# A change to a kernel

A Trainium2 kernel in raw Bass. Each change is traced through the code before it is run; then its result is given, and at the end why.

## The inputs

From the reference program:

~~~python
D_MODEL = 1024
BATCH = 1
SEQ = 256
DEPTH = 1
ATT_HEADS = 8
ATT_KV_HEADS = 2
ATT_HEAD_DIM = 64
ATT_GROUP = ATT_HEADS // ATT_KV_HEADS
WINDOW = 128
ATT_BLOCK = 128
RET_HEADS = 4
RET_KEY_DIM = 128
RET_VAL_DIM = 256
RET_CHUNK = 128
D_FF = -(-8 * D_MODEL // (3 * 256)) * 256
EPS = 1e-6
ATT_Q_W = ATT_HEADS * ATT_HEAD_DIM
ATT_KV_W = ATT_KV_HEADS * ATT_HEAD_DIM
RET_QK_W = RET_HEADS * RET_KEY_DIM
RET_V_W = RET_HEADS * RET_VAL_DIM
IN_WIDTHS = (ATT_Q_W, ATT_KV_W, ATT_KV_W, RET_QK_W, RET_QK_W, RET_V_W, RET_V_W, D_MODEL, D_MODEL)
D_IN = sum(IN_WIDTHS)
CHUNK = 64
MIX_A_WIDTH = D_MODEL // 2
MIX_B_WIDTH = D_MODEL - MIX_A_WIDTH
A_GROUPS = 8
A_GROUP_DIM = MIX_A_WIDTH // A_GROUPS
A_BLOCK = 128
B_HEADS = 8
B_HEAD_DIM = MIX_B_WIDTH // B_HEADS
B_LEFT_CHUNKS = 8
B_BAND = (B_LEFT_CHUNKS + 1) * CHUNK
REL_CLIP = 128
PEER_HEADS = 8
PEER_NKEYS = 128
PEER_EXPERTS = PEER_NKEYS * PEER_NKEYS
PEER_QDIM = 256
PEER_HALF = PEER_QDIM // 2
PEER_TOPK = 16
def setup_inputs(seed=0):
    out = dict(first_inputs(seed))
    for name, value in second_inputs(seed + 1).items():
        if name != "x":
            out[name + "_2"] = value
    return out
def setup_inputs(seed=0):
    import zlib
    import numpy as np
    out = dict(_drawn_inputs(seed))
    spreads = {}
    factors = {'norm_mix': 3.041,
     'att_sinks': 9.862,
     'ret_gn_gain': 6.869,
     'norm_ffn': 3.694,
     'ln_mix_g_2': 3.991,
     'gmlp_norm_g_2': 20.04,
     'q_norm_g_2': 8.0,
     'k_norm_g_2': 8.0,
     'rel_bias_2': 22.477,
     'ln_ffn_g_2': 64.0,
     'gmlp_b_s_2': 3.485}
    for name, (base, spread) in spreads.items():
        noise = np.random.default_rng([zlib.crc32(name.encode()), seed]).standard_normal(out[name].shape)
        drawn = base * np.exp(spread * noise) if base else spread * noise
        out[name] = __import__('jax').numpy.asarray(drawn.astype(out[name].dtype))
    for name, factor in factors.items():
        out[name] = (out[name] * factor).astype(out[name].dtype)
    return out
~~~

## The kernel

This version passes the check below. Parts that the changes do not touch are left out, as marked.

~~~python
import math
from contextlib import ExitStack
import concourse.bass as bass
from concourse import mybir
def two_block_kernel(
    nc, x, x_t, gain_cols, w_in, att_sinks, w_att_o, w_ret_o, w_out, norm_ffn, w_gate, w_up, w_down,
    final_norm, ln_mix_g_2, w_in_2, gmlp_norm_g_2, gmlp_ws_t, rel_bias_2,
    w_out_2, ln_ffn_g_2, peer_w_query_2, peer_keys_t, peer_uv, out,
):
    f32, f32r, u32 = mybir.dt.float32, mybir.dt.float32r, mybir.dt.uint32
    ALU, ACT, AX = mybir.AluOpType, mybir.ActivationFunctionType, mybir.AxisListType
    ds = bass.ds
    P = 128
    S, D = x.shape[1], x.shape[2]
    TB = S // P
    KD = D // P
    EPS = 1e-6
    MASKED = -1e30
    HEADS, KV_HEADS, HD = 8, 2, 64
    GROUP = HEADS // KV_HEADS
    RH, RK, RV = 4, 128, 256
    FF = w_gate.shape[2]
    IN2 = w_in_2.shape[2]
    HALF = D // 2
# ... lines 25 to 27 left out
    CHUNK = 512
    AQ, AK, AV, RQ, RKO, RVO = 0, 512, 640, 768, 1280, 1792
# ... lines 30 to 33 left out
    RET_SCALE = RK ** -0.5
    HD_SCALE = HD ** -0.5
    C_IN, C_ATT, C_RET, C_OUT, C_FF, C_DOWN, C_IN2, C_OUT2, C_QUERY, C_END = 0, 12, 14, 16, 18, 29, 40, 45, 47, 51
# ... lines 37 to 39 left out
        at, first = 0, {}
# ... lines 41 to 44 left out
    TR = numbered(("q_att", 4), ("k_att", 1), ("ret_qk", 4), ("p_att", 6),
                  ("att", 2), ("ret", 4), ("merged", 4), ("norm2", 4), ("ff", 11), ("norm3", 4),
                  ("qk_band", 8), ("p_band", 6), ("mixed", 4), ("norm4", 4), ("query", 8))
    SPLIT = numbered(("att", 2), ("ret", 4), ("merged", 4), ("norm2", 4), ("ff", 11), ("norm3", 4), ("mixed", 4), ("norm4", 4))
    MM = numbered(("s_att", 6), ("ret_s", 4), ("o_att", 2), ("ret_state", 2), ("ret_o", 4),
                  ("s_band", 6), ("gate", 2), ("o_band", 2), ("peer_s", 8))
    RS = numbered(("norm1", 1), ("ret", 1), ("norm2", 2), ("final", 2), ("band", 1), ("gate", 1), ("norm4", 2))
    NORM = numbered(("norm2", 1), ("norm3", 1), ("norm4", 1))
    QUERY_BANKS = [1, 0, 1, 1]
    QUERY_FREED = [C_QUERY // 2 + 1, C_QUERY // 2 + 2, C_QUERY // 2 + 2, C_QUERY // 2 + 3]
    SCORE_JOBS = [(0, 0, 4), (0, 4, 4), (1, 0, 2), (1, 2, 2), (1, 4, 2), (1, 6, 2)]
    G_RET, G_BS, G_Q, G_K, G_MIX, G_COLS = 0, 8, 16, 17, 18, 26
    SC_MIX, SC_AQ, SC_FFN, SC_FINAL, SC_IN2, SC_PEER, SC_COLS = 0, 2, 4, 6, 8, 10, 12
    SCALES = numbered(("norm1", 1), ("norm2", 2), ("final", 1), ("norm4", 2))
    RING = 8
    ROWS = PEER_HEADS * TOPK
    ctx = ExitStack()
    with ctx:
        def sb(name, shape, dt=f32):
            return ctx.enter_context(nc.sbuf_tensor(name, shape, dt))
        def sem(name):
            return ctx.enter_context(nc.semaphore(name))
        RAW, BIG, ARENA = 4 * 2048, TB * IN1, 12288
        AT_RAW = 0
        AT_BIG = AT_RAW + RAW
        AT_ARENA = AT_BIG + BIG
        AT_SPARE = AT_ARENA + ARENA
        SLAB = AT_SPARE + 2 * D
        slab_at = nc.sbuf_base + (-nc.sbuf_base) % 32
        ctx.enter_context(nc.sbuf_tensor("slab", [P, SLAB], f32))
        def at(name, offset, shape, dt=f32):
# ... lines 76 to 84 left out
        proj2 = at("proj2", AT_BIG, [P, TB, IN2])
        ffn_row = at("ffn_row", AT_BIG + 2048, [P, D])
        mix2_row = at("mix2_row", AT_BIG + 3072, [P, D])
        rel_toep = at("rel_toep", AT_BIG + TB * IN2, [P, HEADS, 256])
# ... lines 89 to 92 left out
        probs_of = [at("probs0", AT_ARENA, [P, HEADS, P])[:], at("probs1", AT_ARENA + 1024, [P, HEADS, 2 * P])[:]]
        probs_t = at("probs_t", AT_ARENA + 3072, [P, 24, P])
# ... lines 95 to 103 left out
        kT2 = at("kT2", AT_ARENA + 8192, [HD, HEADS, S])
        sq = at("sq", AT_ARENA + 10240, [P, D])
# ... lines 106 to 110 left out
        gains = sb("gains", [P, G_COLS])
        scales = sb("scales", [P, SC_COLS])
# ... lines 113 to 122 left out
        ws_t = at("ws_t", AT_SPARE + 1024, [P, 8, P])
# ... lines 124 to 133 left out
        den = sb("den", [P, TB, HEADS])
# ... lines 135 to 161 left out
        gemm = [ctx.enter_context(nc.psum_tensor(f"gemm{i}", [P, CHUNK], f32)) for i in range(4)]
        trb = [ctx.enter_context(nc.psum_tensor(f"trb{i}", [P, CHUNK], f32)) for i in range(2)]
        mmb = [ctx.enter_context(nc.psum_tensor(f"mmb{i}", [P, CHUNK], f32)) for i in range(2)]
# ... lines 165 to 167 left out
        xt_landed, w_first = [sem("xt_landed0"), sem("xt_landed1")], sem("w_first")
        xt_hi, xt_split, scale_ready, ws_masked = sem("xt_hi"), sem("xt_split"), sem("scale_ready"), sem("ws_masked")
        w_landed = [[sem(f"w_landed{p}{h}") for h in range(2)] for p in range(2)]
        hi_ready, lo_ready = sem("hi_ready"), sem("lo_ready")
        w_used = sem("w_used")
        g_filled = [sem("g_filled0"), sem("g_filled1")]
        g_free = [sem(f"g_free{i}") for i in range(4)]
        tr_hi = sem("tr_hi")
        tr_filled = sem("tr_filled")
        tr_out = [sem("tr_out0"), sem("tr_out1")]
        mm_filled = sem("mm_filled")
        mm_out = [sem("mm_out0"), sem("mm_out1")]
        consts_made, decay_made, decay_masked = sem("consts_made"), sem("decay_made"), sem("decay_masked")
        var_ready, sd_ready = sem("var_ready"), sem("sd_ready")
        normed = sem("normed")
        squared = sem("squared")
        final_ready = sem("final_ready")
        max_ready, exp_done, probs_ready = sem("max_ready"), sem("exp_done"), sem("probs_ready")
# ... lines 186 to 192 stand in the diff
        row_landed = [sem(f"row_landed{i}") for i in range(RING)]
        keys_landed = sem("keys_landed")
        soft_ready, gelu_done, wgt_done, diag_ready = sem("soft_ready"), sem("gelu_done"), sem("wgt_done"), sem("diag_ready")
        out_ready, stored = sem("out_ready"), sem("stored")
        dve_held = sem("dve_held")
        dve_step, pool_step = sem("dve_step"), sem("pool_step")
        class Steps:
            def __init__(self, engine, own):
                self.engine, self.own, self.n = engine, own, 0
            def put(self, ins):
                ins.then_inc(self.own, 1)
                self.n = self.n + 1
            def settle(self):
                self.engine.wait_ge(self.own, self.n)
            def link(self, ins):
                self.put(ins)
                self.settle()
# ... lines 210 to 220 left out
        IN2_COLS = [D, D + CHUNK, 2 * D, HALF, 0]
        @block.sync
        def _(sp):
# ... lines 224 to 244 left out
            def load_ff(c, par, at):
                for half in range(2):
                    half_free(c, half)
                    dst = raw[:, par, half, :].rearrange("p (k n) -> p k n", k=KD // 2)
# ... lines 249 to 288 left out
        def _(pool):
# ... lines 290 to 311 left out
            pool.wait_ge(tr_filled, TR["merged"] + 4)
            pool.dma_start(ws_t[:], gmlp_ws_t).then_inc(aux_landed, 16)
            pool.dma_start(ffn_row[:], norm_ffn[0].partition_broadcast(P)).then_inc(ffn_landed, 16)
            pool.dma_start(rel_toep[:], bass.AP(tensor=rel_dram, offset=P, ap=[[1, P], [512, HEADS], [1, 256]])).then_inc(late_landed, 16)
            for dst, src in ((final_row, final_norm), (mix2_row, ln_mix_g_2[0]), (gate_row, gmlp_norm_g_2[0]), (peer_row, ln_ffn_g_2[0])):
                pool.dma_start(dst[:], src.partition_broadcast(P)).then_inc(late_landed, 16)
            def remainders(c, quarters):
                for q in quarters:
                    pool.wait_ge(hi_ready, 4 * c + q + 1)
# ... lines 321 to 330 stand in the diff
                for k in range(TOPK):
                    pool.wait_ge(row_free, n * TOPK + k + 1)
                    if n == 0 and k == 6:
                        pool.wait_ge(lo_ready, 4 * (C_QUERY + 3))
                    nc.gpsimd.indirect_dma_start(
                        out=uv_ring[k % RING][:], out_offset=None, in_=peer_uv,
# ... lines 337 to 339 left out
        def _(act):
# ... lines 341 to 353 left out
            def hi_at(c, **kw):
                hi(c - 1, c % 2, landed(c), **kw)
            def squares(b, half):
                cols = slice(half * CHUNK, (half + 1) * CHUNK)
                nc.scalar.activation(junk[:, 4 + 2 * b + half, :], x_sb[:, b, cols], ACT.Square, scale=D ** -0.5,
                                     accum_out=ss[:, 2 * b + half:2 * b + half + 1]).then_inc(squared, 1)
            def scale_of(at):
                return lambda b: scales[:, at + b:at + b + 1]
            def scaled(name, n):
                act.wait_ge(scale_ready, SCALES[name] + n)
            def residual_in(c, b):
                act.wait_ge(g_free[2 * (c % 2) + b], c // 2 + 1)
            def root_of(name, b):
                act.wait_ge(var_ready, RS[name] + b + 1)
                nc.scalar.activation(sd[:, b:b + 1], var[:, b:b + 1], ACT.Sqrt).then_inc(sd_ready, 1)
            def root(name, width):
                act.wait_ge(var_ready, RS[name] + 1)
                nc.scalar.activation(sd[:, 0:width], var[:, 0:width], ACT.Sqrt).then_inc(sd_ready, 1)
# ... lines 372 to 374 left out
            def chunk_out(c, par, dst, func=ACT.Copy, scale=1.0, width=CHUNK):
                for b in range(TB):
                    tile_out(c, par, b, dst(b), func, scale(b), width)
            def softmax_exp(first, b):
                act.wait_ge(max_ready, first + b + 1)
                for h in range(HEADS):
                    nc.scalar.activation(probs_of[b][:, h, :], probs_of[b][:, h, :], ACT.Exp, bias=neg_mx[:, b, h:h + 1],
                                         accum_out=den[:, b, h:h + 1]).then_inc(exp_done, 1)
            def tr_out_copy(n, dst, rows=P, scale=1.0, tiles=4):
                act.wait_ge(tr_filled, n + 1)
                nc.scalar.activation(dst, trb[n % 2][0:rows, :].rearrange("p (k t) -> p k t", k=tiles), ACT.Copy, scale=scale).then_inc(tr_out[n % 2], 1)
            def mm_out_copy(n, dst):
                act.wait_ge(mm_filled, n + 1)
                nc.scalar.activation(dst, mmb[n % 2][:], ACT.Copy).then_inc(mm_out[n % 2], 1)
            def hi_columns(name, jobs=range(4), dst=hT[0], gain=None):
                for n in jobs:
                    half, b = job_of(name, n)
                    t = TR[name] + n
                    act.wait_ge(tr_filled, t + 1)
                    if gain is None:
                        nc.scalar.activation(dst[:, 4 * half:4 * half + 4, b * P:(b + 1) * P],
                                             trb[t % 2][:].rearrange("p (k t) -> p k t", k=4), ACT.Copy).then_inc(tr_hi, 1)
                    else:
                        for k in range(4):
                            ins = nc.scalar.activation(dst[:, 4 * half + k, b * P:(b + 1) * P], trb[t % 2][:, k * P:(k + 1) * P], ACT.Copy,
                                                       scale=gains[:, gain + 4 * half + k:gain + 4 * half + k + 1])
                        ins.then_inc(tr_hi, 1)
            def norm_behind(name, c):
# ... lines 403 to 415 stand in the diff
                    act.wait_ge(xt_landed[q], 16)
                for k in (2 * q, 2 * q + 1):
                    nc.scalar.activation(hT[0][:, k, :], xT[:, k, :], ACT.Copy, scale=gains[:, G_MIX + k:G_MIX + k + 1]).then_inc(xt_hi, 1)
                hi(None, 0, landed(0), quarters=(q,))
            for b in range(TB):
                act.wait_ge(x_landed[b], 16)
                for half in range(2):
                    squares(b, half)
            root("norm1", TB)
            hi_at(1, n=512)
            scaled("norm1", 1)
            chunk_out(0, 0, lambda b: proj[:, b, AQ:AQ + CHUNK], scale=scale_of(SC_AQ))
            act.wait_ge(consts_made, 5)
            for h in range(RH):
                nc.scalar.activation(decay_q[:, h, :], q_pos[:], ACT.Exp, scale=log_decay[h])
                nc.scalar.activation(decay_k[:, h:h + 1], k_age[:], ACT.Exp, scale=log_decay[h])
                nc.scalar.activation(decay_t[:, h, :], age[:], ACT.Exp, scale=log_decay[h]).then_inc(decay_made, 1)
# ... lines 433 to 486 left out
            def ff_gate(c, par):
                for b in range(TB):
                    act.wait_ge(g_filled[b], c + 1)
                    nc.scalar.activation(ff_silu[:, par, b, :], gemm[2 * par + b][:, 0:256], ACT.Silu,
                                         scale=scales[:, SC_FFN + b:SC_FFN + b + 1]).then_inc(ff_silu_ready, 1)
# ... lines 492 to 512 left out
            for n in range(2, 4):
                hi_at(C_DOWN + n, n=512)
            with act.Fori(0, 3) as i:
                for j in range(2):
                    hi(i * 2 + (C_DOWN + 3 + j), (C_DOWN + 4 + j) % 2, i * 16 + landed(C_DOWN + 4 + j), n=512)
            hi_at(C_DOWN + 10, n=512)
            def squares_of(b, half, at, ready, count):
                act.wait_ge(ready, count)
                nc.scalar.activation(junk[:, at + 2 * b + half, :], x_sb[:, b, half * CHUNK:(half + 1) * CHUNK], ACT.Square,
                                     scale=D ** -0.5, accum_out=ss[:, at + 2 * b + half:at + 2 * b + half + 1]).then_inc(squared, 1)
# ... lines 523 to 567 stand in the diff
            for b in range(TB):
                residual_in(C_OUT2, b)
                squares(b, 0)
            norm_behind("norm4", C_OUT2 + 1)
            def queries_out(n, b):
                scaled("norm4", b + 1)
                tile_out(C_QUERY + n, QUERY_BANKS[n], b, qp[:, n % 2, b, :], scale=scales[:, SC_PEER + b:SC_PEER + b + 1])
            def query_columns(n, b):
                tr_out_copy(TR["query"] + 2 * n + b, qpT[:, n % 2, :, b * P:(b + 1) * P])
            def scores_out(n, b):
                at = b * PEER_HEADS + 2 * n
                mm_out_copy(MM["peer_s"] + 2 * n + b, peer_sc[:, at:at + 2, :].rearrange("p n k -> p (n k)"))
            def best_exp(n, par):
# ... lines 581 to 590 stand in the diff
            hi_at(C_QUERY + 2, quarters=(0, 1))
            best_exp(0, 0)
            hi_at(C_QUERY + 2, quarters=(2, 3))
            nc.scalar.preload_act_table(ACT.Gelu_apprx_tanh)
            for step in (queries_out, query_columns, scores_out):
                for b in range(TB):
                    step(1, b)
            def weigh(n, par, b, exp_next=True, after={}):
                act.wait_ge(soft_ready, n + 1)
                for k in range(TOPK):
# ... lines 601 to 603 left out
                    nc.scalar.activation(hid_g[par][:, k:k + 1], hid[par][:, k:k + 1], ACT.Gelu_apprx_tanh,
                                         scale=scales[:, SC_PEER + b:SC_PEER + b + 1]).then_inc(gelu_done, 1)
                    act.wait_ge(gelu_done, n * TOPK + (k + 1))
                    nc.scalar.activation(wgt[par][:, k:k + 1], hid_g[par][:, k:k + 1], ACT.Copy, scale=g_soft[par][:, k:k + 1]).then_inc(wgt_done, 1)
# ... lines 608 to 628 left out
        def _(dve):
# ... lines 630 to 636 left out
            def lo_at(c, **kw):
                lo(c - 1, c % 2, **kw)
            def lo_columns(name, jobs=range(4), gain=None):
                for n in jobs:
                    half, b = job_of(name, n)
                    t = TR[name] + n
                    dve.wait_ge(tr_hi, SPLIT[name] + n + 1)
                    if gain is None:
                        V.tensor_tensor(hT[1][:, 4 * half:4 * half + 4, b * P:(b + 1) * P], trb[t % 2][:].rearrange("p (k t) -> p k t", k=4),
                                        hT[0][:, 4 * half:4 * half + 4, b * P:(b + 1) * P].bitcast(f32), ALU.subtract).then_inc(tr_out[t % 2], 1)
                    else:
                        for k in range(4):
                            g = gain + 4 * half + k
                            ins = V.scalar_tensor_tensor(out=hT[1][:, 4 * half + k, b * P:(b + 1) * P], in0=trb[t % 2][:, k * P:(k + 1) * P],
                                                         scalar=gains[:, g:g + 1], in1=hT[0][:, 4 * half + k, b * P:(b + 1) * P].bitcast(f32),
                                                         op0=ALU.mult, op1=ALU.subtract)
                        ins.then_inc(tr_out[t % 2], 1)
# ... lines 654 to 675 left out
            def variance(name, b):
                dve.wait_ge(squared, SQUARES[name] + (3 if b == 0 else 4))
                V.tensor_scalar(var[:, b:b + 1], ss[:, 2 * b:2 * b + 1], ss[:, 2 * b + 1:2 * b + 2], EPS, ALU.add, ALU.add).then_inc(var_ready, 1)
# ... lines 679 to 707 left out
            def finish_softmax():
                for b in range(TB):
                    w = (b + 1) * P
                    V.tensor_tensor(probs_of[b], probs_of[b], den[:, b, :].unsqueeze(2).to_broadcast([P, HEADS, w]),
                                    ALU.mult).then_inc(probs_ready, 1)
# ... lines 713 to 834 left out
            def residual(c, n, tiles=range(TB), scale=None):
                p = c % 2
                for b in tiles:
                    dve.wait_ge(g_filled[b], c + 1)
                    xs = x_sb[:, b, n * CHUNK:(n + 1) * CHUNK]
                    if scale is None:
                        ins = V.tensor_tensor(xs, gemm[2 * p + b][:], xs, ALU.add)
                    else:
                        ins = V.scalar_tensor_tensor(out=xs, in0=xs, scalar=scales[:, scale + b:scale + b + 1], in1=gemm[2 * p + b][:], op0=ALU.mult, op1=ALU.add)
                    ins.then_inc(g_free[2 * p + b], 1)
            def norm_behind(name, c, row, at, scale=None):
                dve.wait_ge(g_free[2 * (1 - c % 2)], (c - 1) // 2 + 1)
                gained(0, 0, row)
                residual(c, 1, (0,), scale)
                dve.wait_ge(g_free[2 * (c % 2)], c // 2 + 1)
                gained(0, 1, row)
# ... lines 851 to 866 stand in the diff
            norm_behind("norm2", C_OUT + 1, ffn_row, SC_FFN)
            def ff_up(c, par):
                for b in range(TB):
                    dve.wait_ge(ff_silu_ready, (c - C_FF) * 2 + (b + 1))
                    V.scalar_tensor_tensor(out=ff_rows[:, par, b, :], in0=gemm[2 * par + b][:, 256:512], scalar=scales[:, SC_FFN + b:SC_FFN + b + 1],
                                           in1=ff_silu[:, par, b, :], op0=ALU.mult, op1=ALU.mult).then_inc(g_free[2 * par + b], 1)
            def ff_lo(f, par):
                p = (TR["ff"] + par) % 2
# ... lines 875 to 899 left out
            V.memset(ws_t[64:P, :, 0:64], 0.0).then_inc(ws_masked, 1)
            def down_in(b):
                dve.wait_ge(g_filled[b], C_IN2)
                for n in range(2):
                    xs = x_sb[:, b, n * CHUNK:(n + 1) * CHUNK]
                    V.tensor_tensor(xs, gemm[2 * n + b][:], xs, ALU.add).then_inc(g_free[2 * n + b], len([c for c in range(C_DOWN, C_IN2) if c % 2 == n]))
                for n in range(2):
                    dve.wait_ge(g_free[2 * n + b], (C_IN2 - 2 + n) // 2 + 1)
                    gained(b, n, mix2_row)
            def times_gain(b):
                for n in range(2):
# ... lines 911 to 918 stand in the diff
            dve.wait_ge(squared, SQUARES["final"] + 4)
# ... lines 920 to 927 stand in the diff
            me.link(V.tensor_tensor(s2, s2, first, ALU.mult))
# ... lines 929 to 935 stand in the diff
                    dve.wait_ge(g_free[2 * n + b], (C_IN2 + n) // 2 + 1)
            for b in range(TB):
                qk = proj2[:, b, D:2 * D]
                me.link(V.tensor_tensor(sq[:], qk, qk, ALU.mult))
                me.link(V.tensor_reduce(ss[:, 16 * b:16 * b + 16], sq[:].rearrange("p (h d) -> p h d", d=HD), axis=AX.X, op=ALU.add))
            V.tensor_scalar(var[:, 0:32], ss[:, 0:32], 1.0 / HD, EPS, ALU.mult, ALU.add).then_inc(var_ready, 1)
            inverse_root(0, 32, RS["band"])
# ... lines 943 to 990 stand in the diff
            norm_behind("norm4", C_OUT2 + 1, peer_row, SC_PEER, SC_FINAL)
            lo_at(C_QUERY + 1, quarters=(0,))
            dve.sem_inc(row_free, RING)
            def top16(values, rest, top, ix):
                me.settle()
                dve.sem_inc(dve_held, 1)
                me.put(V.max(top[:, 0:8], values))
                me.settle()
                dve.sem_inc(dve_held, 1)
                me.put(V.max_index(ix[:, 0:8], top[:, 0:8], values))
                me.put(V.match_replace(rest, top[:, 0:8], values, -3.0e38))
# ... lines 1002 to 1083 left out
        def _(pe):
# ... lines 1085 to 1088 left out
            def mm_bank(n):
                if n >= 2:
                    pe.wait_ge(mm_out[n % 2], n // 2)
                return mmb[n % 2]
            def tr_ready(n):
                pe.wait_ge(tr_out[n % 2], n // 2 + 1)
            def mm_ready(n):
                pe.wait_ge(mm_out[n % 2], n // 2 + 1)
            def turn(n, sources, rows=P):
                bank = tr_bank(n)
                for i, src in enumerate(sources):
                    last = nc.tensor.transpose(bank[0:rows, i * P:i * P + src.shape[0]], src, ident[0:src.shape[0], 0:src.shape[0]])
                last.then_inc(tr_filled, 1)
# ... lines 1102 to 1127 left out
            def product_at(c, **kw):
                product(c, c % 2, c // 2, **kw)
            def columns(name, source, jobs):
                for n in jobs:
                    half, b = job_of(name, n)
                    rows = source(n, half, b)
                    turn(TR[name] + n, [rows[:, i * P:(i + 1) * P] for i in range(4)])
            def columns_ready(name):
                def wait(q, b):
                    if q % 2 == 0:
                        tr_ready(TR[name] + [n for n in range(4) if job_of(name, n) == (q // 2, b)][0])
                return wait
            def norm_columns(name, b):
                def rows(n, half, b):
                    pe.wait_ge(normed, 4 * NORM[name] + n + 1)
                    return xn[:, b, half * CHUNK:(half + 1) * CHUNK]
                return lambda: columns(name, rows, (2 * b, 2 * b + 1))
# ... lines 1145 to 1158 left out
            def scores(name, keys, jobs=range(6)):
                for n in jobs:
                    b, h0, hn = SCORE_JOBS[n]
                    bank, w = mm_bank(MM[name] + n), (b + 1) * P
                    for h in range(hn):
                        last = nc.tensor.matmul(bank[:, h * w:(h + 1) * w], qT[:, h0 + h, b * P:(b + 1) * P], keys(h0 + h)[:, 0:w],
                                                start=True, stop=True)
                    last.then_inc(mm_filled, 1)
# ... lines 1167 to 1183 left out
            def turn_probs(p_name, first, jobs=range(6)):
                for n in jobs:
                    b, h0, hn = SCORE_JOBS[n]
                    if n in (0, 2):
                        pe.wait_ge(probs_ready, first + b + 1)
                    turn(TR[p_name] + n, [probs_of[b][:, h0 + h, kb * P:(kb + 1) * P] for h in range(hn) for kb in range(b + 1)])
            def mix_values(p_name, o_name, values, tiles=range(TB)):
                for b in tiles:
                    for n in ((0, 1), (2, 3, 4, 5))[b]:
                        tr_ready(TR[p_name] + n)
                    bank = mm_bank(MM[o_name] + b)
                    for h in range(HEADS):
                        for kb in range(b + 1):
                            last = nc.tensor.matmul(bank[:, h * HD:(h + 1) * HD], probs_t[:, (h if b == 0 else 8 + 2 * h + kb), :],
                                                    values(kb, h), start=(kb == 0), stop=(kb == b))
                    last.then_inc(mm_filled, 1)
# ... lines 1200 to 1209 left out
            def ret_state():
# ... lines 1211 to 1213 left out
                for n in range(2):
                    bank = mm_bank(MM["ret_state"] + n)
                    for i in range(2):
                        h = 2 * n + i
                        last = nc.tensor.matmul(bank[:, i * RV:(i + 1) * RV], proj[:, 0, RKO + h * RK:RKO + (h + 1) * RK],
                                                proj[:, 0, RVO + h * RV:RVO + (h + 1) * RV], start=True, stop=True)
                    last.then_inc(mm_filled, 1)
            def ret_out(heads):
# ... lines 1222 to 1225 left out
                for h in heads:
                    pe.wait_ge(ret_qd_ready, h + 1)
                    mm_ready(MM["ret_s"] + h)
                    bank = mm_bank(MM["ret_o"] + h)
                    for c in range(TB):
                        last = nc.tensor.matmul(bank[:, c * RV:(c + 1) * RV], ret_s[:, h, c, :], proj[:, c, RVO + h * RV:RVO + (h + 1) * RV],
                                                start=True, stop=(c == 0))
                    last = nc.tensor.matmul(bank[:, RV:2 * RV], ret_qk[:, h, 0, P:2 * P], state[:, h, :], start=False, stop=True)
# ... lines 1234 to 1254 left out
            product_at(C_RET + 1, before={(2, 0): lambda: columns("merged", merged_rows, (0, 1))})
            product_at(C_OUT, before={(1, 1): lambda: columns("merged", merged_rows, (2, 3))}, ready=columns_ready("merged"))
            product_at(C_OUT + 1, by_tile=True, before={(2, 1): norm_columns("norm2", 0)})
            n_ff = TR["ff"]
            def ff_rows_turned(i, par):
                p = (n_ff + par) % 2
                for b in range(TB):
                    pe.wait_ge(g_free[2 * par + b], i + (C_FF // 2 + 1))
                pe.wait_ge(tr_out[p], i + (n_ff + par) // 2)
                for fk in range(2):
                    for b in range(TB):
# ... lines 1266 to 1272 stand in the diff
                product(i * 2 + (C_FF + 2), 0, i + (C_FF + 2) // 2)
                ff_rows_turned(i, 1)
            for f in range(N_FF):
                c = C_DOWN + f
                last_f = f == N_FF - 1
                for q, b in [(q, b) for b in range(TB) for q in range(4)] if last_f else [(q, b) for q in range(4) for b in range(TB)]:
                    k, n = q // 2, q % 2
                    if b == 0:
                        pe.wait_ge(lo_ready, 4 * c + q + 1)
                    if q == 0:
                        tr_ready(n_ff + f)
                    if f == 0 and k == 0:
                        pe.wait_ge(g_free[2 * n + b], C_DOWN // 2 + (1 - n))
                    last = three(gemm[2 * n + b][:], [a[:, 2 * f + k, :] for a in ffT], [w[:, q, 0:CHUNK] for w in w_split], b,
                                 f == 0 and k == 0, last_f and k == 1)
                    done(q, b, last)
                if f == 0:
                    ff_rows_turned(5, 0)
# ... lines 1291 to 1327 stand in the diff
                    pe.wait_ge(g_free[2 * QUERY_BANKS[n] + b], QUERY_FREED[n])
                    turn(TR["query"] + 2 * n + b, [qp[:, n % 2, b, i * P:(i + 1) * P] for i in range(4)])
            def key_scores(n, tiles=range(TB)):
                pe.wait_ge(keys_landed, 16)
                for b in tiles:
                    tr_ready(TR["query"] + 2 * n + b)
                    bank = mm_bank(MM["peer_s"] + 2 * n + b)
                    for i in range(4):
                        last = nc.tensor.matmul(bank[:, i * P:(i + 1) * P], qpT[:, n % 2, i, b * P:(b + 1) * P], keys_t[:, 4 * n + i, :],
# ... lines 1337 to 1343 stand in the diff
                bank = 2 * QUERY_BANKS[n] + b
                if b == 0:
                    pe.wait_ge(lo_ready, c * 4 + (q + 1))
                if q == 0:
                    pe.wait_ge(g_free[bank], QUERY_FREED[n] - 1)
                for k in (2 * q, 2 * q + 1):
                    last = three(gemm[bank][:], [a[:, k, :] for a in hT],
                                 [w[:, q, (k % 2) * CHUNK:(k % 2 + 1) * CHUNK] for w in w_split], b, k == 0, k == KD - 1)
                done(q, b, last)
# ... lines 1353 to 1358 left out
            def add_rows(b, i, begin=False, end=False, after={}):
                for k in range(TOPK):
                    pe.wait_ge(diag_ready, i * TOPK + (b * ROWS + k + 1))
                    for n in range(2):
                        last = nc.tensor.matmul(gemm[2 * b + n][:], diag[k % 4][:], uv_ring[k % RING][:, D + n * CHUNK:D + (n + 1) * CHUNK],
# ... lines 1364 to 1414 left out
~~~

## The check

Each version is built for the chip and then run in the instruction-level simulator with its race detector on. The run must end, and the outputs must be finite and agree with the reference within bounds. A version can fail by a data race, a semaphore race, a deadlock, NaN or inf, wrong values, a read of memory that it has not written, or a refusal by the build. The simulator fills memory that was never written with NaN and refuses most reads of bytes that still belong to an earlier tile. The race detector takes semaphore waits and drains, with what follows from them, as order. Queue order serves between TensorE's matmuls and transposes, except in the row-tile case below; on another engine it does not order a compute instruction's write after an earlier compute instruction's read, whatever the distance. It also counts as data races, when nothing orders them, two engines on one PSUM bank and 32-partition quadrant, reads included; two matmuls from different row tiles of one tiling mode into one bank and quadrant; and two Pool instructions in which different Q7 cores both read or both write the same 16 partitions, the cores being counted from each operand's start partition. A wait on an engine's compute instruction covers its earlier compute instructions. Most reads of SBUF or PSUM bytes last written under another tensor's name are refused, padding included.

## Change 1, to the kernel above

~~~diff
--- before.py
+++ after.py
@@ -186,7 +186,7 @@
         sink_ready = sem("sink_ready")
         ret_kd_ready, ret_qd_ready, ret_ready = sem("ret_kd_ready"), sem("ret_qd_ready"), sem("ret_ready")
         merged_ready, ff_silu_ready = sem("merged_ready"), sem("ff_silu_ready")
-        gate_v_ready, mixed_a_ready, qk_normed = sem("gate_v_ready"), sem("mixed_a_ready"), sem("qk_normed")
+        gate_v_ready, qk_normed = sem("gate_v_ready"), sem("qk_normed")
         rel_filled, rel_stored, rel_loaded = sem("rel_filled"), sem("rel_stored"), sem("rel_loaded")
         expert_ready, best_ready, gexp_done = sem("expert_ready"), sem("best_ready"), sem("gexp_done")
         row_free, row_dotted = sem("row_free"), sem("row_dotted")
@@ -321,10 +321,8 @@
                     pool.wait_ge(lo_ready, 4 * c + q)
                     nc.gpsimd.tensor_tensor(w_split[1][:, q, :], raw[:, c % 2, q // 2, (q % 2) * 1024:(q % 2 + 1) * 1024],
                                             w_split[0][:, q, :].bitcast(f32), ALU.subtract).then_inc(lo_ready, 1)
-            remainders(C_FF, (2, 3))
-            pool.wait_ge(mixed_a_ready, TB)
+            pool.wait_ge(qk_normed, TB)
             pool.dma_start(keys_t[:], peer_keys_t).then_inc(keys_landed, 16)
-            remainders(C_QUERY, (2, 3))
             remainders(C_QUERY + 1, (1, 2, 3))
             for n in range(TB * PEER_HEADS):
                 pool.wait_ge(expert_ready, n + 1)
@@ -403,13 +401,14 @@
                 residual_in(c, 0)
                 hi_at(c + 1, quarters=(0, 1))
                 hi_columns(name, (0, 1))
+                hi_at(c + 1, quarters=(2, 3))
                 squares(0, 1)
-                hi_at(c + 1, quarters=(2, 3))
                 root_of(name, 0)
-                residual_in(c, 1)
-                hi_columns(name, (2, 3))
-                squares(1, 1)
-                root_of(name, 1)
+                if name == "norm2":
+                    residual_in(c, 1)
+                    hi_columns(name, (2, 3))
+                    squares(1, 1)
+                    root_of(name, 1)
             act.wait_ge(gains_landed, 16)
             for q in range(4):
                 if q < 2:
@@ -523,45 +522,53 @@
             def root_at(at, job):
                 act.wait_ge(var_ready, job + 1)
                 nc.scalar.activation(sd[:, at:at + TB], var[:, at:at + TB], ACT.Sqrt).then_inc(sd_ready, 1)
+            hi_at(C_IN2, quarters=(0, 1))
             hi_columns("norm3", (0, 1))
-            hi_at(C_IN2)
+            hi_at(C_IN2, quarters=(2, 3))
             hi_columns("norm3", (2, 3))
             for b in range(TB):
                 for half in range(2):
                     squares_of(b, half, 0, g_free[2 * half + b], (C_IN2 - 2 + half) // 2 + 1)
             root_at(0, RS["final"])
+            hi_at(C_IN2 + 1, quarters=(0,))
             for b in range(TB):
                 for half in range(2):
                     squares_of(b, half, 4, final_ready, 2 * b + half + 1)
+            hi_at(C_IN2 + 1, quarters=(1,))
             root_at(2, RS["final"] + 1)
-            for n in range(3):
-                hi_at(C_IN2 + n + 1)
-                if n == 0:
-                    scaled("final", 1)
-                chunk_out(C_IN2 + n, n % 2, lambda b: proj2[:, b, IN2_COLS[n]:IN2_COLS[n] + CHUNK], scale=scale_of(SC_IN2))
-                if n == 1:
-                    root("band", 32)
-            for n in range(8):
-                b, is_k, four = n // 4, (n // 2) % 2, n % 2
-                if is_k:
-                    tr_out_copy(TR["qk_band"] + n, kT2[:, 4 * four:4 * four + 4, b * P:(b + 1) * P], rows=HD, scale=gains[0:HD, G_K:G_K + 1])
+            def in2_out(n, func=ACT.Copy):
+                chunk_out(C_IN2 + n, n % 2, lambda b: proj2[:, b, IN2_COLS[n]:IN2_COLS[n] + CHUNK], func, scale=scale_of(SC_IN2))
+            def key_columns(b):
+                for n in (4 * b + 2, 4 * b + 3):
+                    tr_out_copy(TR["qk_band"] + n, kT2[:, 4 * (n % 2):4 * (n % 2) + 4, b * P:(b + 1) * P], rows=HD, scale=gains[0:HD, G_K:G_K + 1])
+            hi_at(C_IN2 + 1, quarters=(2, 3))
+            scaled("final", 1)
+            in2_out(0)
+            hi_at(C_IN2 + 2)
+            in2_out(1)
+            root("band", 32)
+            hi_at(C_IN2 + 3)
+            in2_out(2)
+            key_columns(0)
             hi_at(C_IN2 + 4, quarters=(0,))
+            key_columns(1)
+            hi_at(C_IN2 + 4, quarters=(1,))
             softmax_exp(2, 0)
-            hi_at(C_IN2 + 4, quarters=(1,))
-            softmax_exp(2, 1)
             hi_at(C_IN2 + 4, quarters=(2, 3))
-            chunk_out(C_IN2 + 3, 1, lambda b: proj2[:, b, HALF:D], ACT.Gelu_apprx_tanh, scale=scale_of(SC_IN2))
+            in2_out(3, ACT.Gelu_apprx_tanh)
             for b in range(TB):
                 act.wait_ge(g_free[2 + b], (C_IN2 + 3) // 2 + 1)
                 nc.scalar.activation(xn[:, b, 0:HALF], proj2[:, b, HALF:D], ACT.Square, accum_out=ss[:, b:b + 1]).then_inc(squared, 1)
+            softmax_exp(2, 1)
             root("gate", TB)
             nc.scalar.preload_act_table(ACT.Gelu_apprx_tanh)
+            def probs_columns(jobs):
+                for n in jobs:
+                    tr_out_copy(TR["p_band"] + n, probs_t[:, 4 * n:4 * n + 4, :])
+            probs_columns((0, 1))
+            in2_out(4, ACT.Gelu_apprx_tanh)
+            probs_columns((2, 3, 4, 5))
             hi_at(C_OUT2)
-            chunk_out(C_IN2 + 4, 0, lambda b: proj2[:, b, 0:HALF], ACT.Gelu_apprx_tanh, scale=scale_of(SC_IN2))
-            for n in range(6):
-                tr_out_copy(TR["p_band"] + n, probs_t[:, 4 * n:4 * n + 4, :])
-            for b in range(TB):
-                mm_out_copy(MM["o_band"] + b, proj2[:, b, D:D + HALF])
             hi_columns("mixed")
             nc.scalar.preload_act_table(ACT.Sqrt)
             hi_at(C_OUT2 + 1)
@@ -581,10 +588,13 @@
                 act.wait_ge(best_ready, n + 1)
                 nc.scalar.activation(g_exp[par][:], best[par][:], ACT.Exp, bias=neg_best[par][:], accum_out=g_sum[par][:]).then_inc(gexp_done, 1)
             queries_out(0, 0)
+            residual_in(C_OUT2 + 1, 1)
+            hi_columns("norm4", (2, 3))
             query_columns(0, 0)
-            hi_at(C_QUERY + 1, quarters=(0,))
+            squares(1, 1)
+            root_of("norm4", 1)
             scores_out(0, 0)
-            hi_at(C_QUERY + 1, quarters=(1, 2, 3))
+            hi_at(C_QUERY + 1)
             queries_out(0, 1)
             query_columns(0, 1)
             scores_out(0, 1)
@@ -851,16 +861,20 @@
                 lo_at(c + 1, quarters=(0, 1))
                 lo_columns(name, (0, 1))
                 dve.wait_ge(g_free[2 * (1 - c % 2) + 1], (c - 1) // 2 + 1)
+                lo_at(c + 1, quarters=(2, 3))
+                if name == "norm4":
+                    variance(name, 0)
+                    inverse_root(0, 1, RS[name], dst=scales[:, at:at + 1], done=scale_ready)
                 gained(1, 0, row)
-                variance(name, 0)
-                inverse_root(0, 1, RS[name], dst=scales[:, at:at + 1], done=scale_ready)
                 residual(c, 1, (1,), scale)
                 dve.wait_ge(g_free[2 * (c % 2) + 1], c // 2 + 1)
                 gained(1, 1, row)
                 lo_columns(name, (2, 3))
+                if name == "norm2":
+                    variance(name, 0)
+                    inverse_root(0, 1, RS[name], dst=scales[:, at:at + 1], done=scale_ready)
                 variance(name, 1)
                 inverse_root(1, 1, RS[name] + 1, dst=scales[:, at + 1:at + 2], done=scale_ready)
-                dve.wait_ge(lo_ready, 4 * (c + 2))
             lo_at(C_OUT + 1)
             residual(C_OUT, 0)
             dve.wait_ge(ffn_landed, 16)
@@ -911,8 +925,9 @@
                     cols = slice(n * CHUNK, (n + 1) * CHUNK)
                     V.tensor_tensor(x_sb[:, b, cols], x_sb[:, b, cols], final_row[:, cols], ALU.mult).then_inc(final_ready, 1)
             down_in(0)
+            lo_at(C_IN2, quarters=(0,))
             lo_columns("norm3", (0, 1))
-            lo_at(C_IN2, quarters=(0, 1))
+            lo_at(C_IN2, quarters=(1,))
             down_in(1)
             lo_at(C_IN2, quarters=(2, 3))
             lo_columns("norm3", (2, 3))
@@ -920,8 +935,10 @@
             both_variances(0).then_inc(var_ready, 1)
             for b in range(TB):
                 times_gain(b)
+            lo_at(C_IN2 + 1, quarters=(0,))
             first, v, s2 = scales[:, SC_FINAL:SC_FINAL + TB], var[:, 2:2 + TB], newton[:, 4:4 + TB]
             inverse_root(0, TB, RS["final"], dst=first)
+            lo_at(C_IN2 + 1, quarters=(1,))
             dve.wait_ge(squared, SQUARES["final"] + 8)
             me.link(V.tensor_tensor(s2, ss[:, 4:8:2], ss[:, 5:8:2], ALU.add))
             me.link(V.tensor_tensor(s2, s2, first, ALU.mult))
@@ -929,7 +946,7 @@
             V.tensor_scalar(v, s2, EPS, None, ALU.add).then_inc(var_ready, 1)
             inverse_root(2, TB, RS["final"] + 1, dst=s2)
             V.tensor_tensor(scales[:, SC_IN2:SC_IN2 + TB], s2, first, ALU.mult).then_inc(scale_ready, 1)
-            lo_at(C_IN2 + 1)
+            lo_at(C_IN2 + 1, quarters=(2, 3))
             lo_at(C_IN2 + 2)
             for n in range(2):
                 for b in range(TB):
@@ -943,48 +960,71 @@
             for b in range(TB):
                 qk = proj2[:, b, D:2 * D].rearrange("p (h d) -> p h d", d=HD)
                 V.tensor_tensor(qk, qk, rstd[:, 16 * b:16 * b + 16].unsqueeze(2).to_broadcast([P, 16, HD]), ALU.mult).then_inc(qk_normed, 1)
-            for n in range(8):
-                b, is_k, four = n // 4, (n // 2) % 2, n % 2
-                t = TR["qk_band"] + n
-                if not is_k:
+            def query_band(b):
+                for n in (4 * b, 4 * b + 1):
+                    t, four = TR["qk_band"] + n, n % 2
                     dve.wait_ge(tr_filled, t + 1)
                     V.tensor_scalar(qT[:, 4 * four:4 * four + 4, b * P:(b + 1) * P], trb[t % 2][0:HD, :].rearrange("p (h t) -> p h t", h=4),
                                     gains[0:HD, G_Q:G_Q + 1], HD_SCALE, ALU.mult, ALU.mult).then_inc(tr_out[t % 2], 1)
-                elif four:
-                    lo_at(C_IN2 + 3, quarters=(2 * b, 2 * b + 1))
-            for n, (b, h0, hn) in enumerate(SCORE_JOBS):
-                m, w = MM["s_band"] + n, (b + 1) * P
-                dve.wait_ge(mm_filled, m + 1)
-                V.tensor_tensor(probs_of[b][:, h0:h0 + hn, :], mmb[m % 2][:].rearrange("p (h j) -> p h j", h=hn),
-                                rel_toep[:, h0:h0 + hn, w - 1::-1] if w < 256 else rel_toep[:, h0:h0 + hn, ::-1], ALU.add).then_inc(mm_out[m % 2], 1)
-            for p in range(2):
-                dve.wait_ge(mm_out[p], (MM["s_band"] + 6) // 2)
-            for b in range(TB):
+            def band_scores(jobs):
+                for n in jobs:
+                    b, h0, hn = SCORE_JOBS[n]
+                    m, w = MM["s_band"] + n, (b + 1) * P
+                    dve.wait_ge(mm_filled, m + 1)
+                    V.tensor_tensor(probs_of[b][:, h0:h0 + hn, :], mmb[m % 2][:].rearrange("p (h j) -> p h j", h=hn),
+                                    rel_toep[:, h0:h0 + hn, w - 1::-1] if w < 256 else rel_toep[:, h0:h0 + hn, ::-1], ALU.add).then_inc(mm_out[m % 2], 1)
+            def band_max(b, jobs_out):
+                for p in range(2):
+                    dve.wait_ge(mm_out[p], (MM["s_band"] + jobs_out) // 2)
                 w = (b + 1) * P
                 me.link(V.memset(probs_of[b][0:64, :, w - 64:w], MASKED))
                 me.link(V.tensor_reduce(mx[:, b, :], probs_of[b], axis=AX.X, op=ALU.max))
                 V.tensor_scalar(neg_mx[:, b, :], mx[:, b, :], -1.0, None, ALU.mult).then_inc(max_ready, 1)
-            lo_at(C_IN2 + 4)
-            dve.wait_ge(exp_done, 2 * TB * HEADS + 1)
-            me.link(V.reciprocal(den[:], den[:]))
-            finish_softmax()
+            lo_at(C_IN2 + 3, quarters=(0,))
+            query_band(0)
+            lo_at(C_IN2 + 3, quarters=(1,))
+            query_band(1)
+            lo_at(C_IN2 + 3, quarters=(2, 3))
+            band_scores((0, 1))
+            band_max(0, 2)
+            lo_at(C_IN2 + 4, quarters=(0,))
+            band_scores((2, 3))
+            lo_at(C_IN2 + 4, quarters=(1,))
+            band_scores((4, 5))
+            band_max(1, 6)
+            lo_at(C_IN2 + 4, quarters=(2, 3))
             dve.wait_ge(squared, SQUARES["gate"] + 2)
             V.tensor_scalar(var[:, 0:TB], ss[:, 0:TB], 1.0 / HALF, EPS, ALU.mult, ALU.add).then_inc(var_ready, 1)
             inverse_root(0, TB, RS["gate"])
             for b in range(TB):
                 V.scalar_tensor_tensor(out=proj2[:, b, HALF:D], in0=proj2[:, b, HALF:D], scalar=rstd[:, b:b + 1], in1=gate_row[:],
                                        op0=ALU.mult, op1=ALU.mult).then_inc(gate_v_ready, 1)
-            lo_at(C_OUT2)
-            for b in range(TB):
-                m = MM["gate"] + b
+            dve.wait_ge(exp_done, 2 * TB * HEADS + 1)
+            me.link(V.reciprocal(den[:], den[:]))
+            def band_out(b):
+                m = MM["o_band"] + b
                 dve.wait_ge(mm_filled, m + 1)
-                bank = mmb[m % 2][:].rearrange("p (g c) -> p g c", g=8)
-                V.tensor_tensor(sq[:, b * HALF:(b + 1) * HALF].rearrange("p (g c) -> p g c", g=8), bank,
-                                gains[:, G_BS:G_BS + 8].unsqueeze(2).to_broadcast([P, 8, HD]), ALU.add).then_inc(mm_out[m % 2], 1)
-                dve.wait_ge(mm_out[m % 2], m // 2 + 1)
+                V.tensor_tensor(proj2[:, b, D:D + HALF].rearrange("p (h d) -> p h d", h=HEADS), mmb[m % 2][:].rearrange("p (h d) -> p h d", h=HEADS),
+                                den[:, b, :].unsqueeze(2).to_broadcast([P, HEADS, HD]), ALU.mult).then_inc(mm_out[m % 2], 1)
+            for b in range(TB):
                 dve.wait_ge(g_free[b], (C_IN2 + 4) // 2 + 1)
-                V.tensor_tensor(proj2[:, b, 0:HALF], proj2[:, b, 0:HALF], sq[:, b * HALF:(b + 1) * HALF], ALU.mult).then_inc(mixed_a_ready, 1)
-            lo_columns("mixed")
+            for n in range(2):
+                m = MM["gate"] + n
+                dve.wait_ge(mm_filled, m + 1)
+                for g in range(4):
+                    u = proj2[:, :, (4 * n + g) * HD:(4 * n + g + 1) * HD]
+                    ins = V.scalar_tensor_tensor(out=u, in0=mmb[m % 2][:, g * P:(g + 1) * P].rearrange("p (b c) -> p b c", b=TB),
+                                                 scalar=gains[:, G_BS + 4 * n + g:G_BS + 4 * n + g + 1], in1=u, op0=ALU.add, op1=ALU.mult)
+                    if g < 3:
+                        me.put(ins)
+                    else:
+                        ins.then_inc(mm_out[m % 2], 1)
+            lo_at(C_OUT2, quarters=(0, 1))
+            band_out(0)
+            lo_columns("mixed", (0, 1))
+            lo_at(C_OUT2, quarters=(2, 3))
+            band_out(1)
+            lo_columns("mixed", (2, 3))
             lo_at(C_OUT2 + 1)
             me.settle()
             residual(C_OUT2, 0, scale=SC_FINAL)
@@ -1266,7 +1306,7 @@
                         at = fk * S + b * P
                         last = nc.tensor.transpose(trb[p][:, at:at + P], ff_rows[:, par, b, fk * P:(fk + 1) * P], ident[:])
                 last.then_inc(tr_filled, 1)
-            product_at(C_FF, by_tile=True, ready=columns_ready("norm2"), before={(2, 0): norm_columns("norm2", 1)})
+            product_at(C_FF, by_tile=True, ready=columns_ready("norm2"), before={(3, 0): norm_columns("norm2", 1)})
             with pe.Fori(0, 5) as i:
                 product(i * 2 + (C_FF + 1), 1, i + (C_FF + 1) // 2)
                 ff_rows_turned(i, 0)
@@ -1291,37 +1331,44 @@
             product_at(C_IN2, by_tile=True, ready=columns_ready("norm3"), before={(0, 0): norm_columns("norm3", 0), (2, 0): norm_columns("norm3", 1)})
             product_at(C_IN2 + 1)
             product_at(C_IN2 + 2)
-            for n in range(8):
-                b, is_k, four = n // 4, (n // 2) % 2, n % 2
-                if n % 4 == 0:
+            def turn_band(b, is_k):
+                if not is_k:
                     pe.wait_ge(qk_normed, b + 1)
-                at = D + HALF * is_k + 4 * four * HD
-                turn(TR["qk_band"] + n, [proj2[:, b, at + i * HD:at + (i + 1) * HD] for i in range(4)], rows=HD)
-            for n in range(6, 8):
-                tr_ready(TR["qk_band"] + n)
-            scores("s_band", lambda h: kT2[:, h, :])
-            product_at(C_IN2 + 3)
-            product_at(C_IN2 + 4)
+                for four in range(2):
+                    at = D + HALF * is_k + 4 * four * HD
+                    turn(TR["qk_band"] + 4 * b + 2 * is_k + four, [proj2[:, b, at + i * HD:at + (i + 1) * HD] for i in range(4)], rows=HD)
+            def score_band(jobs):
+                for n in ((0, 1, 2, 3) if jobs[0] == 0 else (4, 5, 6, 7) if jobs[0] == 2 else ()):
+                    tr_ready(TR["qk_band"] + n)
+                scores("s_band", lambda h: kT2[:, h, :], jobs)
+            product_at(C_IN2 + 3, before={(0, 0): lambda: turn_band(0, 0), (0, 1): lambda: turn_band(0, 1), (1, 0): lambda: turn_band(1, 0),
+                                          (1, 1): lambda: turn_band(1, 1), (2, 0): lambda: score_band((0, 1)), (3, 0): lambda: score_band((2, 3))})
+            product_at(C_IN2 + 4, before={(0, 0): lambda: score_band((4, 5))})
+            for n in range(6):
+                b, h0, hn = SCORE_JOBS[n]
+                if n in (0, 2):
+                    pe.wait_ge(exp_done, TB * HEADS + 1 + (b + 1) * HEADS)
+                turn(TR["p_band"] + n, [probs_of[b][:, h0 + h, kb * P:(kb + 1) * P] for h in range(hn) for kb in range(b + 1)])
             pe.wait_ge(gate_v_ready, TB)
             pe.wait_ge(ws_masked, 1)
-            for b in range(TB):
-                bank = mm_bank(MM["gate"] + b)
-                for g in range(8):
-                    last = nc.tensor.matmul(bank[:, g * HD:(g + 1) * HD], ws_t[:, g, :], proj2[:, b, HALF + g * HD:HALF + (g + 1) * HD],
-                                            start=True, stop=True)
+            for n in range(2):
+                bank = mm_bank(MM["gate"] + n)
+                for g in range(4):
+                    at = HALF + (4 * n + g) * HD
+                    last = nc.tensor.matmul(bank[:, g * P:(g + 1) * P], ws_t[:, 4 * n + g, :], proj2[:, :, at:at + HD], start=True, stop=True)
                 last.then_inc(mm_filled, 1)
-            turn_probs("p_band", 2)
             for b in range(TB):
                 pe.wait_ge(g_free[b], (C_IN2 + 2) // 2 + 1)
-            mix_values("p_band", "o_band", lambda kb, h: proj2[:, kb, 2 * D + h * HD:2 * D + (h + 1) * HD])
+            def band_values(b):
+                mix_values("p_band", "o_band", lambda kb, h: proj2[:, kb, 2 * D + h * HD:2 * D + (h + 1) * HD], (b,))
             def mixed_rows(n, half, b):
-                if half == 0:
-                    pe.wait_ge(mixed_a_ready, b + 1)
-                else:
-                    mm_ready(MM["o_band"] + b)
+                for m in ((MM["gate"], MM["gate"] + 1) if half == 0 else (MM["o_band"] + b,)):
+                    mm_ready(m)
                 return proj2[:, b, D * half:D * half + HALF]
-            product_at(C_OUT2, before={(0, 0): lambda: columns("mixed", mixed_rows, (0, 1)), (1, 0): lambda: columns("mixed", mixed_rows, (2, 3))},
-                       ready=columns_ready("mixed"))
+            band_values(0)
+            columns("mixed", mixed_rows, (0, 1))
+            band_values(1)
+            product_at(C_OUT2, before={(1, 0): lambda: columns("mixed", mixed_rows, (2, 3))}, ready=columns_ready("mixed"))
             product_at(C_OUT2 + 1, by_tile=True, before={(2, 1): norm_columns("norm4", 0)})
             def turn_queries(n, tiles=range(TB)):
                 for b in tiles:
@@ -1337,7 +1384,7 @@
                                                 start=True, stop=True)
                     last.then_inc(mm_filled, 1)
             product_at(C_QUERY, by_tile=True, ready=columns_ready("norm4"),
-                       before={(2, 0): norm_columns("norm4", 1), (1, 1): lambda: turn_queries(0, (0,)), (2, 1): lambda: key_scores(0, (0,))})
+                       before={(0, 1): lambda: (norm_columns("norm4", 1)(), turn_queries(0, (0,)), key_scores(0, (0,)))})
             product_at(C_QUERY + 1, before={(1, 0): lambda: turn_queries(0, (1,)), (2, 0): lambda: key_scores(0, (1,))})
             def query_part(n, q, b):
                 c = C_QUERY + n
~~~

### Trace

1. The hunks, in order.
 - Semaphores: `mixed_a_ready` is removed.
 - Pool: `remainders(C_FF, (2, 3))` and `remainders(C_QUERY, (2, 3))` are removed, and the `keys_t` DMA now waits for `qk_normed`.
 - ACT `norm_behind`: `hi_at(c + 1, quarters=(2, 3))` moves ahead of `squares(0, 1)`, and the tile-1 tail runs only for norm2.
 - ACT second block: `hi_at` is cut into quarters, `in2_out`, `key_columns` and `probs_columns` are added, and the o_band copies are dropped.
 - ACT queries: the norm4 tile-1 tail is placed between `queries_out(0, 0)` and `scores_out(0, 0)`.
 - DVE `norm_behind`: `lo_at(c + 1, quarters=(2, 3))` is added, `variance(name, 0)` moves to a place that depends on the name, and the `lo_ready` wait is removed.
 - DVE middle: `lo_at` is cut into quarters; `band_scores`, `band_max`, `band_out` and a gate combine per group appear.
 - PE: the norm2 hook moves from (2, 0) to (3, 0). The band turns and scores become hooks of C_IN2+3 and C_IN2+4, the gate matmul takes both tiles at once, and the norm4 hooks gather at (0, 1).

2. `lo_ready` after the Pool removals. For norm2, c = C_OUT+1 = 17, so c+1 = 18 = C_FF. For norm4, c = 46, so c+1 = 47 = C_QUERY. Does DVE make all four remainders of both? It does: `lo_at(c + 1, quarters=(0, 1))` is followed by the new `lo_at(c + 1, quarters=(2, 3))`. Pool's remaining `remainders(C_QUERY + 1, (1, 2, 3))` waits first for 4·48+1 = 193, which DVE's `lo_at(C_QUERY + 1, quarters=(0,))` brings. The count closes.

3. `keys_t` after `qk_normed`. Its address is in lines left out. Among the printed names, `sq` was last used in the old gate sum and is now last read by the linked q/k reduction, before `qk_normed`. Nothing further can be said from the printed lines.

4. `norm_behind` on ACT for norm2, first trip. The queue is: `residual_in(c, 0)`, `hi_at(18, (0, 1))`, `hi_columns("norm2", (0, 1))`, `hi_at(18, (2, 3))`, `squares(0, 1)`, `root_of("norm2", 0)`, then `residual_in(c, 1)`, `hi_columns("norm2", (2, 3))`, `squares(1, 1)`, `root_of("norm2", 1)`.
 `root_of` opens with `act.wait_ge(var_ready, RS[name] + b + 1)`. RS gives norm1 1 and ret 1, so RS["norm2"] = 2, and the wait for b = 0 is `var_ready` >= 3.

5. The DVE side for norm2. The queue is: `gained(0, 0)`, residual of tile 0, `gained(0, 1)`, `lo_at(18, (0, 1))`, `lo_columns("norm2", (0, 1))`, the `g_free` wait, `lo_at(18, (2, 3))`, `gained(1, 0)`, residual of tile 1, `gained(1, 1)`, `lo_columns("norm2", (2, 3))`. Only then comes the new `if name == "norm2":` with `variance(name, 0)`.
 `lo_columns` for n = 2 waits at `dve.wait_ge(tr_hi, SPLIT[name] + n + 1)`. SPLIT is att 2, ret 4, merged 4, so norm2 starts at 10 and the wait is `tr_hi` >= 13.

6. Question: can `tr_hi` reach 13 before `var_ready` reaches 3? The thirteenth `tr_hi` is the `.then_inc(tr_hi, 1)` of job 2 in ACT's `hi_columns(name, (2, 3))`, which stands behind `root_of(name, 0)` on ACT. Jobs 0 and 1 bring only 12. The third `var_ready` is `variance(name, 0)`, which stands behind `lo_columns(name, (2, 3))` on DVE; norm1 and ret bring only 2.
 ACT therefore holds at `var_ready` 2 of 3, and DVE at `tr_hi` 12 of 13. Each engine takes its queue in order, so neither goes past its wait.

7. Could some other increment open either wait? In the numbering, RS and SPLIT assign each count to one job, and the next jobs in program order (norm2 tile 1, ff, norm3) lie behind the same two waits. PE cannot help: its transposes of norm2 jobs 2 and 3 raise `tr_filled`, and neither `tr_hi` nor `var_ready` is theirs. The earlier order was sound because `variance(name, 0)` came before `residual(c, 1, (1,), scale)` and needed only `squares(0, 1)`. The cycle holds on every schedule.

8. Is the squared count a further help? `variance(name, 0)` asks for SQUARES + 3, which `squares(0, 1)` supplies ahead of the root. The value is there, but DVE does not get as far as asking. The finding stands.

9. norm4, for comparison. DVE runs `variance(name, 0)` straight after `lo_at(c + 1, quarters=(2, 3))`, so ACT's `root_of("norm4", 0)` is met. ACT then does `queries_out(0, 0)`, for which PE needs only tile 0, and at (0, 1) PE turns norm4 jobs 2 and 3 from `gained(1, 0)` and `gained(1, 1)`. `hi_columns("norm4", (2, 3))` follows, then DVE's `lo_columns` frees the trb banks for the query turns. This path closes.

10. Band and gate, briefly. `mm_out` for s_band is jobs 18 to 23: `band_max(0, 2)` waits for 10 and `band_max(1, 6)` for 12, which match. The PE waits on `exp_done` are 25 and 33, matching DVE's 33. The gate banks hold four groups of 128 fp32 columns, 512 in all, one bank. The Trainium skill's PSUM page limits one matmul output to one bank, and each matmul here writes 128 columns with `start=True`; nothing accumulates, so cleared bits do no harm. `gains[:, G_BS + g]` is a legal [P, 1] scalar, with one PSUM tensor input per instruction. Multiplying by `1/den` after the values are mixed gives the same result, since the sum is linear.

11. Weighing. The band rewrite shows no fault in the printed lines. The norm2 cycle between ACT's `root_of(name, 0)` and DVE's `lo_columns(name, (2, 3))` is met much earlier, in the first block, and on every schedule. The forecast is that the run stops there with ACT and DVE waiting on each other.

Verdict before the run: it deadlocks (chance of passing: 3 in 100).

### Result

The version deadlocked.

~~~text
DeadlockException: Deadlock detected!
simulate(): machine quiescent with 18 timeline(s) still parked — deadlock:
  core 0 I-1797: parked on SemWait { wait: SyncWait { sync_type: semaphore, id: 138, ant_name: Some("var_ready"), wait_mode: sem_ge_imm, wait_value: Some(3), wait_reg: None }, receive_overhead_ns: 8 }
  core 0 I-389: parked on SemWait { wait: SyncWait { sync_type: semaphore, id: 153, ant_name: Some("qk_normed"), wait_mode: sem_ge_imm, wait_value: Some(2), wait_reg: None }, receive_overhead_ns: 8 }
  core 0 I-4230: parked on SemWait { wait: SyncWait { sync_type: semaphore, id: 128, ant_name: Some("tr_hi"), wait_mode: sem_ge_imm, wait_value: Some(13), wait_reg: None }, receive_overhead_ns: 7 }
[cut]
~~~

## Trying a fix

Step 6 found this fault: ACT is parked on `var_ready` 3 in `root_of("norm2", 0)`, and DVE on `tr_hi` 13 in `lo_columns`, job 2. Pool's wait for `qk_normed` 2 is a bystander. With ACT's order kept, the variance has to precede that `lo_columns`; after `gained(1, 1, row)`, both normed halves still go out first.

~~~diff
--- before.py
+++ after.py
@@ -870,8 +870,8 @@
                 dve.wait_ge(g_free[2 * (c % 2) + 1], c // 2 + 1)
                 gained(1, 1, row)
-                lo_columns(name, (2, 3))
                 if name == "norm2":
                     variance(name, 0)
                     inverse_root(0, 1, RS[name], dst=scales[:, at:at + 1], done=scale_ready)
+                lo_columns(name, (2, 3))
                 variance(name, 1)
                 inverse_root(1, 1, RS[name] + 1, dst=scales[:, at + 1:at + 2], done=scale_ready)
~~~

Tile 0's variance now needs only the squares that ACT issues before `root_of("norm2", 0)`, so `var_ready` reaches 3, ACT goes on to `hi_columns("norm2", (2, 3))`, and `tr_hi` reaches 13. No count changes, and norm4 keeps its order. The main risk is a second fault in the rewritten band, gate or query part, which the first stop hid, or the reuse of the left-out `keys_t` bytes. The printed counts there close, so a pass is likelier. Chance of passing: 77 in 100.

The patched version passed the check.

The run confirms that the moved block ends the deadlock and that this version, band, gate and query parts included, meets the check; it was not run on a chip, and no run tested those hunks alone. The patch cures the cycle. It gives up norm2's `lo_columns(name, (2, 3))` ahead of tile 0's variance and inverse root. Norm4's place, before `gained(1, 0, row)`, would also do by the printed waits.

## Why change 1 failed

The deciding rule is in the code's wait values plus the Trainium skill's strict FIFO for the ScalarE and VectorE queues: two waits, each for an increment queued behind the other, never open. Its hang page lists unsatisfiable semaphore waits as a cause, so a chip would hang too (not run). Before the change `variance(name, 0)` stood ahead of `residual(c, 1, (1,), scale)`, so the root was met first.

The trace in hindsight. The forecast of the deadlock was right, and steps 4 to 7 decided it. Step 3 left the address of `keys_t` open because it is in lines left out; the failing run does not reach that DMA, and only the patched version's simulator pass speaks to it. Steps 9 and 10, on norm4 and the band and gate, were not reached in the failing run; the patched version keeps those lines and passes, which settles them for the check only.

To carry over. When a change moves a producer behind another wait on one engine, check for each wait it now stands behind whether that wait's increment depends, by queue order or through the waits of any further engine, on the wait that the moved producer is to satisfy.
